# A change to a kernel

A Trainium2 kernel in Tile. Each change is traced through the code before it is run; then its result is given, and at the end why.

## The inputs

From the reference program:

~~~python
D_MODEL = 1024
BATCH = 1
SEQ = 512
DEPTH = 1
DEC_BATCH = 1
DEC_SEQ = 512
PAST_LEN = 128
MIX_WIDTH = D_MODEL
RET_WIDTH = MIX_WIDTH // 2
SSM_WIDTH = MIX_WIDTH - RET_WIDTH
RET_HEADS = 4
RET_HEAD_DIM = RET_WIDTH // RET_HEADS
RET_CHUNK = 128
ROPE_BASE = 10000.0
SSM_GROUP = 16
SSM_GROUPS = SSM_WIDTH // SSM_GROUP
SSM_STATE = 64
DT_MIN = 1e-3
DT_MAX = 1e-1
D_FF = 2816
CONV_WIDTH = 3
EPS = 1e-6
IN_WIDTH = 4 * RET_WIDTH + SSM_WIDTH
kernel_name = "hybrid_retention_s5_encoder"
_drawn_inputs = setup_inputs
def setup_inputs(seed: int = 0) -> dict:
    key = jax.random.key(seed)
    ks = jax.random.split(key, 24)
    f32 = jnp.float32
    nrm = lambda k, s, sc: jax.random.normal(k, s, f32) * sc
    n_idx = jnp.arange(SSM_STATE, dtype=f32)
    sdir = (DEPTH, 2, SSM_GROUPS)
    return {
        "x_prompt": jax.random.normal(ks[0], (BATCH, SEQ, D_MODEL), f32),
        "x_sample": jax.random.normal(ks[1], (DEC_BATCH, DEC_SEQ, D_MODEL), f32),
        "norm_mix": 1.0 + nrm(ks[2], (DEPTH, D_MODEL), 0.02),
        "w_in": nrm(ks[3], (DEPTH, D_MODEL, IN_WIDTH), D_MODEL ** -0.5),
        "ret_gn_gain": 1.0 + nrm(ks[4], (DEPTH, RET_WIDTH), 0.02),
        "s5_lambda_re": -0.5 + nrm(ks[5], sdir + (SSM_STATE,), 0.01),
        "s5_lambda_im": math.pi * n_idx + nrm(ks[6], sdir + (SSM_STATE,), 0.01),
        "s5_log_dt": jax.random.uniform(ks[7], sdir, f32, math.log(DT_MIN), math.log(DT_MAX)),
        "s5_B_re": nrm(ks[8], sdir + (SSM_STATE, SSM_GROUP), (2 * SSM_GROUP) ** -0.5),
        "s5_B_im": nrm(ks[9], sdir + (SSM_STATE, SSM_GROUP), (2 * SSM_GROUP) ** -0.5),
        "s5_C_re": nrm(ks[10], sdir + (SSM_GROUP, SSM_STATE), SSM_STATE ** -0.5),
        "s5_C_im": nrm(ks[11], sdir + (SSM_GROUP, SSM_STATE), SSM_STATE ** -0.5),
        "s5_D": nrm(ks[12], (DEPTH, SSM_WIDTH), 1.0),
        "s5_glu_w": nrm(ks[13], (DEPTH, SSM_WIDTH, SSM_WIDTH), SSM_WIDTH ** -0.5),
        "s5_glu_b": nrm(ks[14], (DEPTH, SSM_WIDTH), 0.01),
        "w_out": nrm(ks[15], (DEPTH, MIX_WIDTH, D_MODEL), MIX_WIDTH ** -0.5),
        "norm_ffn": 1.0 + nrm(ks[16], (DEPTH, D_MODEL), 0.02),
        "w_up": nrm(ks[17], (DEPTH, D_MODEL, 2 * D_FF), D_MODEL ** -0.5),
        "conv_w": nrm(ks[18], (DEPTH, CONV_WIDTH, 2 * D_FF), CONV_WIDTH ** -0.5),
        "conv_b": nrm(ks[19], (DEPTH, 2 * D_FF), 0.01),
        "w_down": nrm(ks[20], (DEPTH, D_FF, D_MODEL), D_FF ** -0.5),
        "norm_final": 1.0 + nrm(ks[21], (D_MODEL,), 0.02),
    }
def setup_inputs(seed=0):
    import zlib
    import numpy as np
    out = dict(_drawn_inputs(seed))
    spreads = {}
    factors = {'norm_mix': 2.988,
     'ret_gn_gain': 6.801,
     's5_lambda_re': 200.0,
     's5_C_im': 110.152,
     's5_glu_b': 189.086,
     'norm_ffn': 10.848,
     'conv_b': 21.665,
     'norm_final': 20.689,
     's5_lambda_im': 39.32,
     's5_log_dt': 40.664,
     's5_B_re': 55.352,
     's5_B_im': 52.728,
     's5_C_re': 64.0}
    for name, (base, spread) in spreads.items():
        noise = np.random.default_rng([zlib.crc32(name.encode()), seed]).standard_normal(out[name].shape)
        drawn = base * np.exp(spread * noise) if base else spread * noise
        out[name] = __import__('jax').numpy.asarray(drawn.astype(out[name].dtype))
    for name, factor in factors.items():
        out[name] = (out[name] * factor).astype(out[name].dtype)
    return out
~~~

## The kernel

This version passes the check below. Parts that the changes do not touch are left out, as marked.

~~~python
import math
from contextlib import ExitStack
import numpy as np
import concourse.bass as bass
import concourse.tile as tile
from concourse import mybir
from concourse._compat import with_exitstack
F32 = mybir.dt.float32
F32R = mybir.dt.float32r
I32 = mybir.dt.int32
AF = mybir.ActivationFunctionType
ALU = mybir.AluOpType
PSUM = bass.MemoryType.PSUM
DRAM = bass.MemoryType.DRAM
P = 128
NK = 8
NT = 1024
NH = 4
NG = 32
NF = 22
EPS = 1e-6
SX = 64
XD = 2 * NG * SX
RSQRT_MAGIC = 1597463007.0
RND = 12582912.0
# ... lines 26 to 31 left out
INV_PI = 0.3183098861837907
def with_free(ap, offset, dims):
    return bass.AP(tensor=ap.tensor, offset=ap.offset + offset, ap=[list(ap.ap[0])] + [list(d) for d in dims])
@with_exitstack
def trunk_kernel(ctx: ExitStack, tc: tile.TileContext, xT, w_in, w_out, w_up, w_dn, w_glu, vec, s5p, s5d, cst, gain, outT):
    nc = tc.nc
    V, A, G, T = nc.vector, nc.scalar, nc.gpsimd, nc.tensor
    cp = ctx.enter_context(tc.tile_pool(name="cp", bufs=1))
    wp = ctx.enter_context(tc.tile_pool(name="wp", bufs=2))
    gp = ctx.enter_context(tc.tile_pool(name="gp", bufs=GSLOTS))
    pp = ctx.enter_context(tc.tile_pool(name="pp", bufs=1, space=PSUM))
    dp = ctx.enter_context(tc.tile_pool(name="dp", bufs=1, space=DRAM))
    ctx.enter_context(tc.manual_schedule(engines={mybir.EngineType.PE}))
    def slot(dt, name):
        return gp.tile([P, NT], dt, tag="g", name=name)
    def bank(tag, name):
        return pp.tile([P, 512], F32, tag="pb", name=name, bufs=8)
    def mm(out, lhsT, rhs, start, stop):
        T.matmul(out, lhsT, rhs, start=start, stop=stop, skip_group_check=True)
    def mm3(out, aH, aL, bH, bL, start, stop):
        mm(out, aH, bH, start, False)
        mm(out, aH, bL, False, False)
        mm(out, aL, bH, False, stop)
    def tt(out, a, b, op, eng=None):
        (eng or V).tensor_tensor(out=out, in0=a, in1=b, op=op)
    def ts(out, a, s1, op0, s2=None, op1=None):
        if s2 is None:
            V.tensor_scalar(out=out, in0=a, scalar1=s1, scalar2=None, op0=op0)
        else:
            V.tensor_scalar(out=out, in0=a, scalar1=s1, scalar2=s2, op0=op0, op1=op1)
    def stt(out, a, s, b, op0, op1):
        V.scalar_tensor_tensor(out=out, in0=a, scalar=s, in1=b, op0=op0, op1=op1)
    def act(out, a, func=AF.Copy, **kw):
        A.activation(out=out, in_=a, func=func, **kw)
    def hs(h, n=P):
        return slice(h * n, (h + 1) * n)
    def wsplit(raw, name, low=None, alloc=None):
        wH = alloc(F32R, f"{name}_H") if alloc else wp.tile([P, NT], F32R, tag="wH", name=f"{name}_H")
        wL = alloc(F32R, f"{name}_L") if alloc else wp.tile([P, NT], F32R, tag="wL", name=f"{name}_L")
        act(wH, raw)
        tt(wL, raw, wH[:, :].bitcast(F32), ALU.subtract, low or G)
        return wH, wL
    def wload(src, name):
        raw = wp.tile([P, NT], F32, tag="raw", name=f"{name}_r")
        nc.sync.dma_start(out=raw, in_=src)
        return raw
    def wchunk(src, name, low=None, alloc=None):
        return wsplit(wload(src, name), name, low, alloc)
    def rsqrt(dst, src, scale, tmp=None, v=None, t=None):
        if tmp is not None:
            v = tmp.tile(list(dst.shape), F32, tag="rs_v", name="rs_v", bufs=2)[:, :]
            t = tmp.tile(list(dst.shape), F32, tag="rs_t", name="rs_t", bufs=2)[:, :]
        ts(v, src, scale, ALU.mult, EPS, ALU.add)
        ts(dst.bitcast(I32), v.bitcast(I32), -0.5, ALU.mult, RSQRT_MAGIC, ALU.add)
        for _ in range(3):
            tt(t, dst, dst, ALU.mult)
            stt(t, t, -0.5, v, ALU.mult, ALU.mult)
            stt(dst, t, 1.5, dst, ALU.add, ALU.mult)
    vecs = cp.tile([P, VEC_COLS], F32, name="vecs")
    ident = cp.tile([P, P], F32, name="ident")
    ones = cp.tile([P, P], F32, name="ones")
    A.dma_start(out=vecs, in_=vec)
    V.memset(ones, 1.0)
    first_act = cp.tile([P, 1], F32, name="first_act")
    act(first_act, ones[:, 0:1])
    gmix, gffn, gfin = vecs[:, 0:8], vecs[:, 8:16], vecs[:, 16:24]
    glub = vecs[:, 24:28]
    cw = vecs[:, 28:28 + 132].rearrange("p (j f) -> p j f", j=3)
    cb = vecs[:, 160:204]
    hglub = cp.tile([P, 4], F32, name="hglub")
    rr = cp.tile([P, 16], F32, name="rr")
    hr = cp.tile([P, 8], F32, name="hr")
    gains = cp.tile([P, 512], F32, name="gains")
    v_sp = dp.tile([4, P, 2, 512], F32, name="v_sp")
    g_sp = dp.tile([4, P, 2, 512], F32, name="g_sp")
    z_sp = dp.tile([16, NG, 240], F32, name="z_sp")
    c_sp = dp.tile([2, 4, P, 8, P], F32, name="c_sp")
    s5 = ExitStack()
    s1 = s5.enter_context(tc.tile_pool(name="s1", bufs=1))
    early = ExitStack()
    pq = early.enter_context(tc.tile_pool(name="pq", bufs=1))
    xH, xL = [], []
    sqs = slot(F32, "sqs")
    xraw = {}
    def load_x(kf):
        raw = pq.tile([P, NT], F32, tag="xraw", name=f"x{kf}_r", bufs=4)
        nc.sync.dma_start(out=raw, in_=xT[kf])
        xraw[kf] = raw
    def split_x(kf):
        raw = xraw[kf]
        h, lo_ = slot(F32R, f"x{kf}_H"), slot(F32R, f"x{kf}_L")
        act(h, raw, scale=gmix[:, kf:kf + 1])
        stt(lo_, raw, gmix[:, kf:kf + 1], h[:, :].bitcast(F32), ALU.mult, ALU.subtract)
        xH.append(h)
        xL.append(lo_)
    def square_x(kf):
        raw = xraw.pop(kf)
        if kf == 0:
            act(sqs, raw, AF.Square)
        else:
            sq = pq.tile([P, NT], F32, tag="sq", name=f"sq{kf}", bufs=2)
            act(sq, raw, AF.Square)
            tt(sqs, sqs, sq, ALU.add, G)
    def x_block(t, kind, b):
        if kind == "u":
            return t[:, :].rearrange("p (s i) -> p s i", i=8)[:, :, b]
        return t[:, hs(b)]
    wi, wg = {}, {}
    def need_w(j, part):
        if j == 10:
            if 0 not in wg:
                wg[0] = wchunk(w_glu[0], "wg0")
        elif (j, part) not in wi:
            wi[j, part] = wchunk(w_in[2 * j + part], f"wi{j}_{part}", V if j == 0 else None)
    def project(j, kind, evac, hook=None):
        banks = [bank("pm", f"pj{j}_{b}") for b in range(4)]
        for kf in range(NK):
            if hook:
                hook(kf)
            if kf == 0:
                need_w(j, 0)
                need_w(j, 1)
            if kf == 4:
                need_w(j + 1, 0)
            wH, wL = wi[j, kf // 4]
            cs = hs(kf % 4, 256)
            for b in range(8):
                out = banks[b // 2][:, hs(b % 2, 256)]
                mm3(out, x_block(xH[kf], kind, b), x_block(xL[kf], kind, b), wH[:, cs], wL[:, cs],
                    kf == 0 and b % 2 == 0, kf == NK - 1)
            yield 2.62
        del wi[j, 0], wi[j, 1]
        if j < 9:
            need_w(j + 1, 1)
        for b in range(8):
            evac(b, banks[b // 2][:, hs(b % 2, 256)])
            if b % 2:
                yield 0.0
    u_all = []
    def evac_u(hh):
        def f(i, ps):
            if i == 0:
                u_all.extend(slot(F32, f"u_all{2 * hh + n}") for n in range(2))
            if i % 2 or hh == 0:
                for n in range(2):
                    act(u_all[2 * hh + n][:, :].rearrange("p (g i c) -> p g i c", g=8, i=8)[:, :, 7 - i, :],
                        ps[:, hs(n)].rearrange("p (g c) -> p g c", g=8), scale=rr[:, i:i + 1])
            else:
                for n in range(2):
                    ts(u_all[2 * hh + n][:, :].rearrange("p (g i c) -> p g i c", g=8, i=8)[:, :, 7 - i, :],
                       ps[:, hs(n)].rearrange("p (g c) -> p g c", g=8), rr[:, i:i + 1], ALU.mult)
        return f
    def spill(dst, t, b, hh):
        for m in range(2):
            nc.sync.dma_start(out=dst[b // 2 - 1 + m, :, :, hs(hh, 256)],
                              in_=t[:, hs(m, 512)].rearrange("p (b f) -> p b f", b=2))
    def evac_v(hh):
        stage = [None]
        def f(b, ps):
            if b % 4 == 0:
                stage[0] = slot(F32, f"vst{hh}{b}")
            act(stage[0][:, hs(b % 4, 256)], ps, scale=rr[:, 8 + b:9 + b])
            if b % 4 == 3:
                spill(v_sp, stage[0], b, hh)
        return f
    def evac_g(hh):
        stage = [None, None]
        def f(b, ps):
            if b % 4 == 0:
                stage[0], stage[1] = slot(F32, f"gst{hh}{b}"), slot(F32, f"gth{hh}{b}")
            t, th_ = stage[0][:, hs(b % 4, 256)], stage[1][:, hs(b % 4, 256)]
            act(th_, ps, AF.Tanh, scale=hr[:, b:b + 1])
            stt(t, ps, hr[:, b:b + 1], gains[:, hs(hh, 256)], ALU.mult, ALU.mult)
            stt(t, th_, 1.0, t, ALU.add, ALU.mult)
            if b % 4 == 3:
                spill(g_sp, stage[0], b, hh)
        return f
    rot = {}
    rpool = []
    def evac_rot(kind, hh):
        def f(b, ps):
            rp, trigr = rpool
            if (kind, b) not in rot:
                rot[kind, b] = rp.tile([P, 512], F32, tag="rot", name=f"rot_{kind}{b}", bufs=17)
            t1 = rp.tile([P, 256], F32, tag="rt1", name=f"rt1_{kind}{b}{hh}", bufs=2)
            t2 = rp.tile([P, 256], F32, tag="rt2", name=f"rt2_{kind}{b}{hh}", bufs=2)
            swp = with_free(ps, 64, [[128, 2], [-64, 2], [1, 64]])
            cc = with_free(trigr[:, b, 0:64], 0, [[0, 4], [1, 64]])
            ss = with_free(trigr[:, b, 64:192], 0, [[0, 2], [64, 2], [1, 64]])
            tt(t1[:, :].rearrange("p (h d) -> p h d", h=4), ps.rearrange("p (h d) -> p h d", h=4), cc, ALU.mult)
            tt(t2[:, :].rearrange("p (h x d) -> p h x d", h=2, x=2), swp, ss, ALU.mult)
            tt(rot[kind, b][:, hs(hh, 256)], t1[:, :], t2[:, :], ALU.add, G)
        return f
    NS = 2 * NG
    NJ = 9
# ... lines 227 to 229 left out
    def s5_params():
        par = pq.tile([P, 3 * NS], F32, name="par")
        A.dma_start(out=par, in_=s5p[:, 0:3 * NS])
        bst = []
        def load_bc():
            for j, n in enumerate(("b_re", "b_im", "c_re", "c_im")):
                bst.append(slot(F32, n))
                nc.sync.dma_start(out=bst[j], in_=s5p[:, 3 * NS + j * NT:3 * NS + (j + 1) * NT])
        def sm(name):
            return pq.tile([P, NS], F32, tag=name, name=name)
        def horner(out, x, coefs):
            ts(out, x, coefs[0], ALU.mult)
            yield
            for c in coefs[1:]:
                stt(out, out, c, x, ALU.add, ALU.mult)
                yield
        def nearest(out, x, m):
            ts(out, x, m, ALU.mult)
            yield
            ts(out, out, RND, ALU.add)
            yield
            ts(out, out, RND, ALU.subtract)
            yield
        def exp_parts(x, hi_, kf, r, e):
            ts(x, x, -87.0, ALU.max, hi_, ALU.min)
            yield
            yield from nearest(kf, x, LOG2E)
            stt(r, kf, -LN2_HI, x, ALU.mult, ALU.add)
            yield
            stt(r, kf, -LN2_LO, r, ALU.mult, ALU.add)
            yield
            yield from horner(e, r, [1.0 / 5040, 1.0 / 720, 1.0 / 120, 1.0 / 24, 1.0 / 6, 0.5, 1.0])
        def pow2(p, k):
            ts(p, k, 127.0, ALU.add, 8388608.0, ALU.mult)
            return p[:, :].bitcast(F32)
        def both(*gens):
            gens = list(gens)
            while gens:
                for g in list(gens):
                    try:
                        next(g)
                    except StopIteration:
                        gens.remove(g)
                    else:
                        yield
        lre, lim, ldt = par[:, 0:NS], par[:, NS:2 * NS], par[:, 2 * NS:3 * NS]
        kf, r, e = sm("kf"), sm("r"), sm("e")
        qi = pq.tile([P, NS], I32, name="qi")
# ... lines 278 to 292 left out
        def magnitude():
            yield from exp_parts(xr, 0.0, kf, r, e)
            q3 = pow2(qi, kf)
            yield
            tt(em1, e, q3, ALU.mult)
            yield
            ts(k2, q3, 1.0, ALU.subtract)
            yield
            tt(mag, em1, q3, ALU.add)
            yield
            tt(em1, em1, k2, ALU.add)
            yield
# ... lines 305 to 325 left out
        def denominator():
            tt(den, lre, lre, ALU.mult)
            yield
            tt(t0, lim, lim, ALU.mult)
            yield
            tt(den, den, t0, ALU.add)
            yield
            V.reciprocal(out=den, in_=den)
            yield
        yield from both(angle(), magnitude(), denominator())
        load_bc()
        PR = pq.tile([P, NJ, NS], F32, name="PR")
        PI = pq.tile([P, NJ, NS], F32, name="PI")
        tq = pq.tile([P, 4, NS], F32, name="tq")
        tq2 = pq.tile([P, 4, NS], F32, name="tq2")
# ... lines 341 to 384 left out
        Vp = s1.tile([P, NS, NJ], F32, name="Vp")
        Wp = s1.tile([P, NS, NJ], F32, name="Wp")
        for d in range(2):
            gs = slice(d * NG, (d + 1) * NG)
            def src(x, rows):
                a = x[rows, :, gs]
                if d == 0:
                    return with_free(a, 0, [[1, NG], [NS, NJ]])
                return with_free(a, (NJ - 1) * NS, [[1, NG], [-NS, NJ]])
# ... lines 394 to 397 left out
        a8r = s1.tile([P, NS, 2], F32, name="a8r")
        a8i = s1.tile([P, NS, 2], F32, name="a8i")
# ... lines 400 to 405 left out
        def as3(t):
            return t[:, :].rearrange("p (g c) -> p g c", c=16)
# ... lines 408 to 417 left out
    def s5_main():
        Vp, Wp, bbr, bbi, c_re, c_im = (s5t[n] for n in ("Vp", "Wp", "bbr", "bbi", "c_re", "c_im"))
        sp = s5.enter_context(tc.tile_pool(name="sp", bufs=1))
        bcat = sp.tile([P, NT + 16], F32, name="bcat")
# ... lines 422 to 424 left out
        Dd = sp.tile([P, 128], F32, name="Dd")
        nc.sync.dma_start(out=Dd, in_=s5d)
        X = sp.tile([P, 2 * XD], F32, name="X")
# ... lines 428 to 430 left out
        def powers(coef_a, coef_b, gd0, j0, nj, name, eng):
            out = sp.tile([P, 4, nj, 16], F32, tag=f"pw{nj}", name=name, bufs=4)
            tmp = sp.tile([P, 4, nj, 16], F32, tag=f"pt{nj}", name=name + "t", bufs=1)
            o, t = out[:, :, :, :], tmp[:, :, :, :]
            ca, cb_ = (with_free(c[:, gd0 * 16:gd0 * 16 + 1], 0, [[16, 4], [0, nj], [1, 16]]) for c in (coef_a, coef_b))
            va, vb = (with_free(v[:, gd0, j0:j0 + 1], 0, [[NJ, 4], [1, nj], [0, 16]]) for v in (Vp, Wp))
            tt(o, ca, va, ALU.mult, eng)
            tt(t, cb_, vb, ALU.mult, eng)
            tt(o, o, t, ALU.add, eng)
            return out
        U = []
        def u_transposes():
            for n in range(8):
                if n % 2 == 0:
                    U.append(slot(F32, f"U{n // 2}"))
                ps = bank("ps", f"pu{n}")
                for j in range(4):
                    T.transpose(ps[:, hs(j)], u_all[n // 2][:, (n % 2) * 512 + j * P:(n % 2) * 512 + (j + 1) * P], ident)
                act(U[n // 2][:, hs(n % 2, 512)], ps)
                yield
        def Ug(g):
            return U[g // 8][:, hs(g % 8)]
        def s_pieces():
            pcs = [(d, n) for n in range(8) for d in range(2)]
            bp, ls = {}, {}
            def tr(k):
                d, n = pcs[k]
                pt = bank("ps", f"pbt{d}{n}")
                for j in range(4):
                    T.transpose(pt[:, hs(j)], bp[k][:, j, :, :].rearrange("p a b -> p (a b)"), ident)
                ls[k] = sp.tile([P, 512], F32, tag="ls", name=f"ls{d}{n}", bufs=2)
                act(ls[k], pt)
            def sm_(k):
                d, n = pcs[k]
                px = bank("ps", f"px{d}{n}")
                for j in range(4):
                    mm(px[:, hs(j)], ls[k][:, hs(j)], Ug(4 * n + j), j == 0, True)
                act(Xv[:, d, 4 * n:4 * n + 4, :, (1 - d):(64 - d)],
                    px[:, :].rearrange("p (g s k) -> p g s k", g=4, s=2)[:, :, :, d:63 + d])
# ... lines 470 to 478 left out
        def scan():
            def xs(rows, f, b):
                a = X[rows, f:f + 1]
                return with_free(a, 0, [[XD + b - f, 2], [SX, NS]])
            full = slice(0, P)
            ar, ai = (x[:, :, :].rearrange("p (d g) s -> p d (g s)", d=2) for x in (s5t["a8r"], s5t["a8i"]))
            for s in range(1, 63):
                t1 = sp.tile([P, 2, NS], F32, tag="t1", name=f"t1_{s}", bufs=2)
                t2 = sp.tile([P, 2, NS], F32, tag="t2", name=f"t2_{s}", bufs=2)
# ... lines 488 to 493 left out
        def taps():
            for b in range(4):
                cpw = {}
                for n in range(2):
# ... lines 498 to 503 left out
                    if n == 0:
                        pz = bank("ps", f"pz{b}")
                    for j in range(4):
                        g = 8 * b + 4 * n + j
                        q_, x_ = (g % 8) // 2, g % 2
                        rows = slice(32 * q_, 32 * q_ + 32)
                        mm(pz[rows, x_ * 240:x_ * 240 + 128], bcat[:, 512 + g * 16:512 + g * 16 + 32],
                           cpw[n, 1][:, j, 1:9, :].rearrange("p a b -> p (a b)"), x_ == 0, False)
                        mm(pz[rows, x_ * 240 + 112:x_ * 240 + 240], bcat[:, g * 16:g * 16 + 32],
                           cpw[n, 0][:, j, 0:8, :].rearrange("p a b -> p (a b)"), False, True)
                Z = sp.tile([P, 480], F32, tag="z", name=f"Z{b}", bufs=1)
                act(Z, pz[:, 0:480])
# ... lines 516 to 521 left out
        def y_load(n):
            toep = slot(F32, f"toep{n}")
            for i in range(8):
                nc.sync.dma_start(out=toep[16 * i:16 * i + 16, :].rearrange("p (g w) -> p g w", g=8),
                                  in_=z_sp[:, 8 * n:8 * n + 8, 16 * i:16 * i + 128])
            cl = []
            for d in range(2):
                t = slot(F32, f"cy{d}{n}")
                nc.sync.dma_start(out=t[:, :].rearrange("p (g w) -> p g w", g=8), in_=c_sp[d, n])
                cl.append(t)
            s5t["y", n] = toep, cl
        def y_out():
            prev = None
            def transposes(n, ysb):
                yt = slot(F32, f"yT{n}")
                for m in range(2):
                    pt = bank("ps", f"pyt{n}{m}")
                    for j in range(4):
                        T.transpose(pt[:, hs(j)], ysb[:, hs(4 * m + j)], ident)
                    V.tensor_copy(out=yt[:, :].rearrange("p (s i) -> p i s", i=8)[:, 4 * m:4 * m + 4, :],
                                  in_=pt[:, :].rearrange("p (i s) -> p i s", i=4))
                yT.append(yt)
            for n in range(4):
                toep, cl = s5t.pop(("y", n))
# ... lines 546 to 548 left out
                for m in range(2):
                    py = bank("ps", f"py{n}{m}")
                    for j in range(4):
                        g = 8 * n + 4 * m + j
                        out = py[:, hs(j)]
                        mm(out, Ug(g), toep[:, hs(4 * m + j)], j == 0, False)
                        for d in range(2):
                            mm(out, Xv[:, d, g, :, :].rearrange("p s k -> p (s k)"), cl[d][:, hs(4 * m + j)], False, d == 1)
                    act(ysb[:, :].rearrange("p (i g c) -> p g i c", g=8, i=8)[:, 4 * m:4 * m + 4],
                        py[:, :].rearrange("p (g i c) -> p g i c", g=4, i=8), AF.Gelu_apprx_tanh)
                    yield
                if prev:
                    transposes(*prev)
                prev = (n, ysb)
            yield
            transposes(*prev)
        return u_transposes, s_pieces, scan, taps, y_load, y_out
    clock = [0.0]
    def main_stream():
        def first(kf):
            if kf + 4 < NK:
                load_x(kf + 4)
            if kf + 1 < NK:
                split_x(kf + 1)
            if kf < NK - 1:
                square_x(kf)
            if kf == NK - 2:
                square_x(NK - 1)
        warm = bank("ps", "warm")
        for _ in range(T_WARM):
            mm(warm[:, 0:P], ones, ones, True, True)
        raw0 = wp.tile([P, NT], F32, tag="raw", name="wi0_0_r")
        nc.sync.dma_start(out=raw0[:, 0:256], in_=w_in[0, :, 0:256])
        load_x(0)
        nc.sync.dma_start(out=raw0[:, 256:NT], in_=w_in[0, :, 256:NT])
        for kf in range(1, 4):
            load_x(kf)
        w0 = [wp.tile([P, NT], F32R, tag="w" + n, name="wi0_0_" + n) for n in "HL"]
        def first_w(c):
            act(w0[0][:, c], raw0[:, c])
            tt(w0[1][:, c], raw0[:, c], w0[0][:, c].bitcast(F32), ALU.subtract)
        first_w(slice(0, 256))
        split_x(0)
        first_w(slice(256, NT))
        wi[0, 0] = w0
        g0_ = project(0, "u", evac_u(0), hook=first)
        for kf in range(NK - 1):
            yield next(g0_)
        pr = bank("ps", "pr")
        for i in range(8):
            mm(pr[:, i:i + 1], x_block(sqs, "u", i), ones[:, 0:1], i == 0, True)
            mm(pr[:, 8 + i:9 + i], x_block(sqs, "c", i), ones[:, 0:1], False, True)
        rsqrt(rr[:, :], pr[:, 0:16], 1.0 / NT, cp)
        ts(hr, rr[:, 8:16], 0.5, ALU.mult)
        yield from g0_
        u_done.append(0)
        yield from project(1, "u", evac_u(1))
        u_done.append(1)
        for hh in range(2):
            yield from project(2 + hh, "c", evac_g(hh))
        for hh in range(2):
            yield from project(4 + hh, "c", evac_v(hh))
        yield from project(6, "c", lambda b, ps: pend.append((b, ps)))
    pend = []
    def s5_stream():
        yield 0.0
        A.dma_start(out=ident, in_=cst[:, 0:P])
        ts(hglub, glub, 0.5, ALU.mult)
        t = 0.0
        for _ in s5_params():
            t += T_PAR
            yield t
        A.dma_start(out=gains, in_=gain)
        early.close()
        u_tr, s_p, scan, taps, y_load, y_out = s5_main()
        gens, sps = u_tr(), s_p()
        streams.append((max(t, clock[0]), taps_stream(taps)))
        k = 0
        for half, t0 in ((0, T_U0), (1, T_U1)):
            t = max(t, t0)
            while half not in u_done:
                yield t
                t = clock[0] + 0.1
            for _ in range(4):
                next(gens)
                clock[0] += 0.44
                t += 0.5
                yield t
            while k < (11 if half == 0 else 19):
                next(sps)
                clock[0] += 1.3
                k += 1
# ... lines 641 to 643 left out
        for _ in scan():
            t += T_SC
            yield t
        while not taps_done:
# ... lines 648 to 651 left out
        for _ in y_out():
            clock[0] += 3.0
            t += T_Y
            yield t
    taps_done, u_done = [], []
    def taps_stream(taps):
        t = clock[0]
        for _ in taps():
            t += T_TC
            yield t
        taps_done.append(1)
    streams = [(0.0, s5_stream())]
    todo = main_stream()
    more = True
    while more or streams:
        if more:
            cost = next(todo, None)
            if cost is None:
                more = False
            else:
                clock[0] += cost
        while True:
            due = [x for x in streams if not more or x[0] <= clock[0]]
            if not due:
                break
            it = min(due, key=lambda x: x[0])
            streams.remove(it)
            nt = next(it[1], None)
            if nt is not None:
                streams.append((nt, it[1]))
    s5.close()
    ret = ExitStack()
    rp = ret.enter_context(tc.tile_pool(name="rp", bufs=1))
    trig = slot(F32, "trig")
    nc.sync.dma_start(out=trig[:, 0:768], in_=cst[:, 128:896])
    trigr = rp.tile([P, 8, 192], F32, name="trigr")
    for b in range(8):
        ts(trigr[:, b, :], trig[:, hs(b % 4, 192)], rr[:, 8 + b:9 + b], ALU.mult)
    dmask = rp.tile([P, 512], F32, name="dmask")
    xi = slot(F32, "xi")
    zt_ = rp.tile([P, 12], F32, name="zt_")
# ... lines 693 to 695 left out
    def hview(t):
        return t.rearrange("p (h n) -> p h n", h=NH)
    def bh(cols):
        return with_free(cols, 0, [[1, NH], [0, P]])
    def rtile(tag, bufs, name, dt=F32):
        return rp.tile([P, 512], dt, tag=tag, name=name, bufs=bufs)
    ev = evac_rot("k", 0)
    for b, ps in pend:
        ev(b, ps)
    vch, Rst = {}, {}
    def load_v(s):
        for c2 in range(2):
            vt = slot(F32, f"vt{s}{c2}")
            nc.sync.dma_start(out=vt, in_=v_sp[2 * s + c2].rearrange("p b f -> p (b f)"))
            vch[s, 2 * c2], vch[s, 2 * c2 + 1] = vt[:, 0:512], vt[:, 512:1024]
    def kv_states(s):
        if True:
            Rs = [slot(F32, f"R{s}{n}") for n in range(3)]
            prev = {}
            for n in range(3):
                for tag, zc, order in (("f", 0, [0, 1, 2, 3]), ("b", 4, [3, 2, 1, 0])):
# ... lines 717 to 719 left out
                    if n:
                        dec = rtile("misc", 2, f"dec{tag}{s}{c}")
                        tt(hview(dec[:, :]), hview(prev[tag]), bh(zt_[:, 8:12]), ALU.mult, G)
                    yield
                    pk = bank("ps", f"pk{tag}{s}{c}")
                    for h in range(NH):
                        mm(pk[:, hs(h)], kz[:, hs(h)], vch[s, c][:, hs(h)], h == 0, True)
# ... lines 727 to 733 left out
        yield
    def run(*gens):
        for g in gens:
            for _ in g:
                pass
    catH, catL = [None] * 8, [None] * 8
    yH, yL = [], []
    def glu_split(n):
        if True:
            h_, l_ = slot(F32R, f"y{n}_H"), slot(F32R, f"y{n}_L")
            act(h_, yT[n])
            tt(l_, yT[n][:, :], h_[:, :].bitcast(F32), ALU.subtract, G if n % 2 else V)
            yH.append(h_)
            yL.append(l_)
# ... lines 748 to 752 left out
        wH, wL = wg[o // 2]
        oo = o % 2
        catH[4 + o], catL[4 + o] = slot(F32R, f"cat{4 + o}_H"), slot(F32R, f"cat{4 + o}_L")
        for hf in range(2):
# ... lines 757 to 766 left out
    wo, pwo = {}, {}
# ... lines 768 to 771 left out
    for kf, _ in enumerate(project(9, "c", evac_rot("q", 1))):
# ... lines 773 to 779 left out
        for j, kind in enumerate("qk"):
# ... lines 781 to 793 left out
    def stage_b(b):
        qk_t, qf, qb = rt[b]
        pst = bank("ps", f"pst{b}")
        for h in range(NH):
            mm(pst[:, hs(h)], qk_t[1][:, hs(h)], qk_t[0][:, hs(h)], h == 0, True)
        st = rtile("st", 2, f"st{b}")
        tt(st[:, :], pst[:, :], dmask[:, :], ALU.mult)
        rt[b] = st, qf, qb
    osb, ssq, rsq, gts = {}, {}, {}, {}
    def stage_c(b):
        s, c = divmod(b, 4)
        st, qf, qb = rt.pop(b)
        if b % 2 == 0:
            ssq[b // 2] = rp.tile([P, 8], F32, tag="ss", name=f"ss{b}", bufs=2)
        osb[b] = rtile("rot", 17, f"osb{b}")
        gts[b] = rtile("rot", 17, f"gt{b}")
        nc.sync.dma_start(out=gts[b], in_=g_sp[b // 2][:, b % 2, :])
        po = bank("ps", f"po{b}")
        for h in range(NH):
            mm(po[:, hs(h)], st[:, hs(h)], vch[s, c][:, hs(h)], h == 0, False)
            if qf is not None:
                mm(po[:, hs(h)], qf[:, hs(h)], Rst[s, "f", c][:, hs(h)], False, qb is None)
            if qb is not None:
                mm(po[:, hs(h)], qb[:, hs(h)], Rst[s, "b", c][:, hs(h)], False, True)
        oc = osb[b]
        V.tensor_copy(out=oc, in_=po)
        junk = rtile("misc", 2, f"junk{b}")
        for h in range(NH):
            act(junk[:, hs(h)], po[:, hs(h)], AF.Square, accum_out=ssq[b // 2][:, 4 * (b % 2) + h:4 * (b % 2) + h + 1])
    def stage_d(s):
        rsq[s] = rp.tile([P, 8], F32, tag="rs", name=f"rs{s}", bufs=2)
        rsqrt(rsq[s][:, :], ssq[s][:, :], 1.0 / P, rp)
    def stage_e(b):
        s, c = divmod(b, 4)
        oc = osb[b]
        gt = gts[b]
        if b % 2:
            for h in range(NH):
                act(oc[:, hs(h)], oc[:, hs(h)], scale=rsq[b // 2][:, 4 * (b % 2) + h:4 * (b % 2) + h + 1])
            tt(oc, oc[:, :], gt[:, :], ALU.mult, G)
            return
        for h in range(NH):
            stt(oc[:, hs(h)], oc[:, hs(h)], rsq[b // 2][:, 4 * (b % 2) + h:4 * (b % 2) + h + 1], gt[:, hs(h)], ALU.mult, ALU.mult)
    def stage_f(b):
        oc = osb[b]
        pt = bank("pm", f"prt{b}")
        for h in range(NH):
            T.transpose(pt[:, hs(h)], oc[:, hs(h)], ident)
        for h in range(NH):
            act(catH[h][:, hs(b)], pt[:, hs(h)])
            tt(catL[h][:, hs(b)], pt[:, hs(h)], catH[h][:, hs(b)].bitcast(F32), ALU.subtract)
# ... lines 845 to 850 left out
    def out_mm(o, kbs):
        wH, wL = wo[o]
        for hf in range(2):
            fs = hs(hf, 512)
            if (o, hf) not in pwo:
                pwo[o, hf] = bank("pm", f"pw{o}{hf}")
            for kb in kbs:
                mm3(pwo[o, hf], wH[:, hs(kb)], wL[:, hs(kb)], catH[kb][:, fs], catL[kb][:, fs], kb == 4, kb == 3)
    for step in range(9):
        if step < 8:
            stage_a(step)
        if 0 <= step - 1 < 8:
            stage_b(step - 1)
        next(kvs, None)
        if step > 1:
            stage_c(step - 2)
            next(kvs, None)
        if step in (3, 5, 7):
            stage_d(step // 2 - 1)
            stage_e(step - 3)
            stage_e(step - 2)
        if step in (5, 6, 7, 8):
            stage_f(step - 5)
    wo[1] = wchunk(w_out[1], "wo1")
    stage_c(7)
    stage_d(3)
# ... lines 877 to 884 left out
    ret.close()
    g2 = ctx.enter_context(tc.tile_pool(name="g2", bufs=G2SLOTS))
    def slot2(dt, name):
        return g2.tile([P, NT], dt, tag="g2", name=name)
    acc, x2H, x2L = [], [], []
    def token_rsqrt(sq, name, hf):
        pr = bank("ps", f"pr{name}{hf}")
        for i in range(4):
            mm(pr[:, i:i + 1], sq[:, hs(4 * hf + i)], ones[:, 0:1], i == 0, True)
        rt_ = cp.tile([P, 4], F32, tag="rt", name=f"rt{name}{hf}", bufs=2)
        rsqrt(rt_[:, :], pr[:, 0:4], 1.0 / NT, cp)
        rb = []
        for i in range(4):
            rb.append(cp.tile([P, P], F32, tag="rb", name=f"rb{name}{hf}{i}", bufs=4))
            ts(rb[i], ones, rt_[:, i:i + 1], ALU.mult)
        yield
        pb = bank("ps", f"pb{name}{hf}")
        for i in range(4):
            mm(pb[:, hs(i)], rb[i], ident, i == 0, True)
        yield pb
    upw = {}
    sq2 = slot(F32, "sq2")
    for o in range(8):
        xr_ = wload(xT[o], f"xr{o}")
        if o == 7:
            upw[0] = wchunk(w_up[0], "wu0")
        if 0 < o < 7:
            wo[o + 1] = wchunk(w_out[o + 1], f"wo{o + 1}")
        out_mm(o, range(4) if o < 2 else [4, 5, 6, 7, 0, 1, 2, 3])
        acc.append(slot(F32, f"acc{o}"))
        alloc = slot2 if o < G2SLOTS // 2 else slot
        h_, l_ = alloc(F32R, f"x2_{o}_H"), alloc(F32R, f"x2_{o}_L")
        x2H.append(h_)
        x2L.append(l_)
        for hf in range(2):
            fs = hs(hf, 512)
            tt(acc[o][:, fs], pwo[o, hf][:, :], xr_[:, fs], ALU.add)
        act(h_, acc[o], scale=gffn[:, o:o + 1])
        stt(l_, acc[o], gffn[:, o:o + 1], h_[:, :].bitcast(F32), ALU.mult, ALU.subtract)
        if o == 0:
            act(sq2, acc[o], AF.Square)
        else:
            sq = slot(F32, f"sqo{o}")
            act(sq, acc[o], AF.Square)
            tt(sq2[:, :], sq2[:, :], sq[:, :], ALU.add, G)
    R2 = slot(F32, "R2")
    ups = [x for f in range(NF) for x in (f, NF + f)]
    def up_mm(n):
        fb = ups[n]
        wH, wL = upw.pop(n)
        if n % 4 in (1, 2):
            down_load(2 * (n // 4) + n % 4 - 1)
        if n + 1 < len(ups):
            upw[n + 1] = wchunk(w_up[ups[n + 1]], f"wu{ups[n + 1]}")
        pz = [bank("pm", f"pz{fb}{hf}") for hf in range(2)]
        for hf in range(2):
            fs = hs(hf, 512)
            for kb in range(8):
                mm3(pz[hf], wH[:, hs(kb)], wL[:, hs(kb)], x2H[kb][:, fs], x2L[kb][:, fs], kb == 0, kb == 7)
        return fb, pz
    def conv(fb, pz):
        z = slot(F32, f"z{fb}")
        c = slot(F32, f"c{fb}")
        for hf in range(2):
            tt(z[:, hs(hf, 512)], pz[hf][:, :], R2[:, hs(hf, 512)], ALU.mult)
        act(c, z, AF.Identity, scale=cw[:, 1, fb:fb + 1], bias=cb[:, fb:fb + 1])
        yield c
        c2, z2 = (t[:, :].rearrange("p (s t) -> p s t", s=2) for t in (c, z))
        stt(c2[:, :, 1:], z2[:, :, :-1], cw[:, 0, fb:fb + 1], c2[:, :, 1:], ALU.mult, ALU.add)
        stt(c2[:, :, :-1], z2[:, :, 1:], cw[:, 2, fb:fb + 1], c2[:, :, :-1], ALU.mult, ALU.add)
        if fb < NF:
            cval[fb] = c
            return
        yield
        act(c, c, AF.Gelu_apprx_tanh)
        yield
        cv = cval.pop(fb - NF)
        tt(cv, cv[:, :], c[:, :], ALU.mult)
        aH, aL = slot(F32R, f"a{fb}_H"), slot(F32R, f"a{fb}_L")
        act(aH, cv)
        yield
        tt(aL, cv[:, :], aH[:, :].bitcast(F32), ALU.subtract)
        acts[fb - NF] = aH, aL
    cval = {}
    acts = {}
    dnw = {}
    def down_load(fb):
        raw = slot(F32, f"wd{fb}_r")
        nc.sync.dma_start(out=raw, in_=w_dn[fb])
        dnw[fb] = wsplit(raw, f"wd{fb}", None, slot)
    def down(j, hf, side=None, after=None):
        fs = hs(hf, 512)
        for o in range(8):
            pd = bank("ps", f"pd{j}{o}{hf}")
            for n in range(2):
                wH, wL = dnw[2 * j + n]
                aH, aL = acts[2 * j + n]
                mm3(pd, wH[:, hs(o)], wL[:, hs(o)], aH[:, fs], aL[:, fs], n == 0, n == 1)
            tt(acc[o][:, fs], pd[:, :], acc[o][:, fs], ALU.add)
            if after:
                after(o)
            if side and o > 0:
                next(side, None)
    R2h = [token_rsqrt(sq2, "2", hf) for hf in range(2)]
    prev = None
    for n in range(2 * NF):
        fb, pz = up_mm(n)
        if n == 0:
            for g_ in R2h:
                next(g_)
        if n == 1:
            for hf in range(2):
                act(R2[:, hs(hf, 512)], next(R2h[hf]))
        if prev:
            run(conv(*prev))
        prev = (fb, pz)
        if n % 4 == 0 and 0 < n < 2 * NF - 4:
            for hf in range(2):
                down(n // 4 - 1, hf)
    cg = conv(*prev)
    for hf in range(2):
        down(9, hf, cg)
    run(cg)
    def final(q):
        qs = hs(q, 256)
        sq3 = slot(F32, f"sq3{q}")
        pr = bank("ps", f"pf{q}")
        for o in range(8):
            if o == 0:
                act(sq3[:, 0:256], acc[o][:, qs], AF.Square)
            elif o < 7:
                sq = sq3[:, 256 + 256 * (o % 2):512 + 256 * (o % 2)]
                act(sq, acc[o][:, qs], AF.Square)
                tt(sq3[:, 0:256], sq3[:, 0:256], sq, ALU.add)
            else:
                act(sq3[:, 768:NT], acc[o][:, qs], AF.Square)
            if o < 7:
                yield
        mm(pr[:, 0:256], ones, sq3[:, 0:256], True, False)
        mm(pr[:, 0:256], ones, sq3[:, 768:NT], False, True)
        R3 = slot(F32, f"R3{q}")
        rsqrt(R3[:, 0:256], pr[:, 0:256], 1.0 / NT, None, R3[:, 256:512], R3[:, 512:768])
        for o in range(8):
            act(acc[o][:, qs], acc[o][:, qs], scale=gfin[:, o:o + 1])
        yield
        yield
        for o in range(8):
            tt(acc[o][:, qs], acc[o][:, qs], R3[:, 0:256], ALU.mult, G if o in (2, 4, 7) else V)
            nc.sync.dma_start(out=outT[o, :, qs], in_=acc[o][:, qs])
            yield
    fin = []
    for q in range(4):
        qs = hs(q, 256)
        cur = final(q)
        for o in range(8):
            pd = bank("ps", f"pe{o}{q}")
            for n in range(2):
                wH, wL = dnw[20 + n]
                aH, aL = acts[20 + n]
                mm3(pd[:, 0:256], wH[:, hs(o)], wL[:, hs(o)], aH[:, qs], aL[:, qs], n == 0, n == 1)
            tt(acc[o][:, qs], pd[:, 0:256], acc[o][:, qs], ALU.add)
            for g_ in fin:
                next(g_, None)
            if o > 0:
                next(cur, None)
        fin.append(cur)
    for g_ in fin:
        run(g_)
T_WARM = 14
T_PAR = 0.33
T_U0 = 36.0
T_U1 = 48.0
T_SP = 2.0
T_SC = 1.3
T_TC = 5.0
T_Y = 3.0
GSLOTS = 26
G2SLOTS = 16
VEC_COLS = 204
def _consts():
    f = np.float32
    n = np.arange(P)
    c = np.zeros((P, 2444), f)
    c[:, 0:128] = np.eye(P, dtype=f)
    inv = (f(10000.0) ** (-np.arange(64, dtype=f) / f(64))).astype(f)
    t = (np.arange(4)[None, :] * P + n[:, None]).astype(f)
    ang = t[:, :, None] * inv[None, None, :]
    sn = np.sin(ang)
    c[:, 128:896] = np.concatenate([np.cos(ang), -sn, sn], -1).reshape(P, 768)
    lg = np.log1p(-2.0 ** (-5.0 - np.arange(NH)))
    sc = 128.0 ** -0.5
    diff = np.abs(n[:, None] - n[None, :])
    c[:, 896:1408] = (np.exp(lg[None, :, None] * diff[:, None, :]) * sc).reshape(P, 512)
    c[:, 1408:1920] = np.exp(lg[:, None] * (n + 1.0)[None, :]).reshape(1, 512)
    c[:, 1920:2432] = np.exp(lg[:, None] * (128.0 - n)[None, :]).reshape(1, 512)
    c[:, 2432:2436] = np.exp(lg[None, :] * (127.0 - n)[:, None]) * sc
    c[:, 2436:2440] = np.exp(lg[None, :] * n[:, None]) * sc
    c[:, 2440:2444] = np.exp(lg * 128.0)[None, :]
    return c
def _arrange(a):
    c = np.ascontiguousarray
    x = np.concatenate([a["x_prompt"], a["x_sample"]], 0)
    x = x.reshape(NT, NK, P).transpose(1, 2, 0)
    w = a["w_in"][0].reshape(2, 4, P, 10, 256)
    w = w.transpose(3, 0, 2, 1, 4)
    order = [8, 9, 6, 7, 4, 5, 2, 3, 0, 1]
    w_in = w[order].reshape(20, P, NT)
    def tiles(m, nb):
        return m.reshape(-1, P, nb, P).transpose(2, 1, 0, 3).reshape(nb, P, -1)
    w_glu = tiles(a["s5_glu_w"][0], 4).reshape(2, 2, P, 512).transpose(0, 2, 1, 3).reshape(2, P, NT)
    def col(v, n):
        return v.reshape(n, P).T
# ... lines 1097 to 1099 left out
    def dup(m):
        return np.concatenate([m, m], 0)
    def lam(m):
        return dup(m[0].transpose(2, 0, 1).reshape(64, 64))
    ldt = np.broadcast_to(a["s5_log_dt"][0].reshape(1, 64), (P, 64))
    bb = [dup(a[n][0].transpose(2, 0, 1, 3).reshape(64, NT)) for n in ("s5_B_re", "s5_B_im")]
    cc = [dup(a[n][0].transpose(3, 0, 1, 2).reshape(64, NT)) for n in ("s5_C_re", "s5_C_im")]
    s5p = np.concatenate([lam(a["s5_lambda_re"]), lam(a["s5_lambda_im"]), ldt] + bb + cc, 1)
    s5d = np.zeros((4, 32, 4, 2, 16), np.float32)
# ... lines 1109 to 1111 left out
    return {
        "xT": c(x), "w_in": c(w_in), "w_out": c(tiles(a["w_out"][0], 8)), "w_up": c(tiles(a["w_up"][0], 44)),
        "w_dn": c(a["w_down"][0].reshape(NF, P, NT)), "w_glu": c(w_glu), "vec": c(vec), "s5p": c(s5p),
        "s5d": c(s5d.reshape(P, 128)), "cst": _consts(),
        "gain": c(np.broadcast_to(a["ret_gn_gain"][0][None, :], (P, 512))),
    }
def kernel(**inputs):
    import concourse.bacc as _bacc
    from concourse.bass_utils import run_bass_kernel_spmd as _run
    arrays = _arrange({k: np.asarray(v) for k, v in inputs.items()})
    nc = _bacc.Bacc("TRN2", target_bir_lowering=False, num_devices=1)
    args = [nc.dram_tensor(f"in_{n}", v.shape, mybir.dt.from_np(v.dtype), kind="ExternalInput").ap()
            for n, v in arrays.items()]
    args.append(nc.dram_tensor("out_T", (NK, P, NT), F32, kind="ExternalOutput").ap())
    with tile.TileContext(nc, schedule_with_timeline_sim=True) as tc:
        trunk_kernel(tc, *args)
    r = _run(nc, [{f"in_{n}": v for n, v in arrays.items()}], core_ids=[0])
    y = r.results[0]["out_T"].reshape(NT, 2, 512).transpose(1, 2, 0)
    return np.ascontiguousarray(y[0:1]), np.ascontiguousarray(y[1:2])
~~~

## The check

Each version is built for the chip and then run in the instruction-level simulator with its race detector on. The run must end, and the outputs must be finite and agree with the reference within bounds. A version can fail by a data race, a semaphore race, a deadlock, NaN or inf, wrong values, a read of memory that it has not written, or a refusal by the build. The simulator fills memory that was never written with NaN and refuses most reads of bytes that still belong to an earlier tile. Tile gives a tile its slot at its first write; tiles of one tag take their slots in the order in which the code first writes them, while other ready work may be reordered; a deadlock over slots is found when the kernel is built.

## Change 1, to the kernel above

~~~diff
--- before.py
+++ after.py
@@ -143,8 +143,8 @@
                 wg[0] = wchunk(w_glu[0], "wg0")
         elif (j, part) not in wi:
             wi[j, part] = wchunk(w_in[2 * j + part], f"wi{j}_{part}", V if j == 0 else None)
-    def project(j, kind, evac, hook=None):
-        banks = [bank("pm", f"pj{j}_{b}") for b in range(4)]
+    def project(j, kind, evac, hook=None, mid=None):
+        banks = []
         for kf in range(NK):
             if hook:
                 hook(kf)
@@ -156,6 +156,10 @@
             wH, wL = wi[j, kf // 4]
             cs = hs(kf % 4, 256)
             for b in range(8):
+                if kf == 0 and b % 2 == 0:
+                    banks.append(bank("pm", f"pj{j}_{b // 2}"))
+                if kf == 0 and b == 4 and mid:
+                    mid()
                 out = banks[b // 2][:, hs(b % 2, 256)]
                 mm3(out, x_block(xH[kf], kind, b), x_block(xL[kf], kind, b), wH[:, cs], wL[:, cs],
                     kf == 0 and b % 2 == 0, kf == NK - 1)
@@ -592,17 +596,21 @@
         first_w(slice(256, NT))
         wi[0, 0] = w0
         g0_ = project(0, "u", evac_u(0), hook=first)
-        for kf in range(NK - 1):
+        for kf in range(NK):
             yield next(g0_)
-        pr = bank("ps", "pr")
-        for i in range(8):
-            mm(pr[:, i:i + 1], x_block(sqs, "u", i), ones[:, 0:1], i == 0, True)
-            mm(pr[:, 8 + i:9 + i], x_block(sqs, "c", i), ones[:, 0:1], False, True)
-        rsqrt(rr[:, :], pr[:, 0:16], 1.0 / NT, cp)
-        ts(hr, rr[:, 8:16], 0.5, ALU.mult)
+        def token_scale():
+            pr = bank("ps", "pr")
+            for i in range(8):
+                mm(pr[:, i:i + 1], x_block(sqs, "u", i), ones[:, 0:1], i == 0, True)
+                mm(pr[:, 8 + i:9 + i], x_block(sqs, "c", i), ones[:, 0:1], False, True)
+            rsqrt(rr[:, :], pr[:, 0:16], 1.0 / NT, cp)
+            ts(hr, rr[:, 8:16], 0.5, ALU.mult)
+        g1_ = project(1, "u", evac_u(1), mid=token_scale)
+        need_w(1, 1)
+        yield next(g1_)
         yield from g0_
         u_done.append(0)
-        yield from project(1, "u", evac_u(1))
+        yield from g1_
         u_done.append(1)
         for hh in range(2):
             yield from project(2 + hh, "c", evac_g(hh))
@@ -909,7 +917,7 @@
         if o == 7:
             upw[0] = wchunk(w_up[0], "wu0")
         if 0 < o < 7:
-            wo[o + 1] = wchunk(w_out[o + 1], f"wo{o + 1}")
+            wo[o + 1] = wchunk(w_out[o + 1], f"wo{o + 1}", V if o == 1 else None)
         out_mm(o, range(4) if o < 2 else [4, 5, 6, 7, 0, 1, 2, 3])
         acc.append(slot(F32, f"acc{o}"))
         alloc = slot2 if o < G2SLOTS // 2 else slot
@@ -1001,52 +1009,69 @@
         if n % 4 == 0 and 0 < n < 2 * NF - 4:
             for hf in range(2):
                 down(n // 4 - 1, hf)
-    cg = conv(*prev)
-    for hf in range(2):
-        down(9, hf, cg)
-    run(cg)
+    run(conv(*prev))
+    def last_mm(pd, o, cs, fbs, start, stop):
+        for fb in fbs:
+            wH, wL = dnw[fb]
+            aH, aL = acts[fb]
+            mm3(pd, wH[:, hs(o)], wL[:, hs(o)], aH[:, cs], aL[:, cs], start and fb == fbs[0], stop and fb == fbs[-1])
     def final(q):
         qs = hs(q, 256)
         sq3 = slot(F32, f"sq3{q}")
-        pr = bank("ps", f"pf{q}")
         for o in range(8):
-            if o == 0:
-                act(sq3[:, 0:256], acc[o][:, qs], AF.Square)
-            elif o < 7:
-                sq = sq3[:, 256 + 256 * (o % 2):512 + 256 * (o % 2)]
-                act(sq, acc[o][:, qs], AF.Square)
-                tt(sq3[:, 0:256], sq3[:, 0:256], sq, ALU.add)
-            else:
-                act(sq3[:, 768:NT], acc[o][:, qs], AF.Square)
-            if o < 7:
-                yield
-        mm(pr[:, 0:256], ones, sq3[:, 0:256], True, False)
-        mm(pr[:, 0:256], ones, sq3[:, 768:NT], False, True)
-        R3 = slot(F32, f"R3{q}")
-        rsqrt(R3[:, 0:256], pr[:, 0:256], 1.0 / NT, None, R3[:, 256:512], R3[:, 512:768])
+            sq = sq3[:, 0:256] if o == 0 else sq3[:, 768:NT] if o == 7 else sq3[:, hs(1 + o % 2, 256)]
+            act(sq, acc[o][:, qs], AF.Square)
+            if 0 < o < 7:
+                tt(sq3[:, 0:256], sq3[:, 0:256], sq, ALU.add, G)
+            yield
+        yield
+        pr = bank("ps", f"pr3{q}")
+        for i in range(2):
+            mm(pr[:, i:i + 1], sq3[:, hs(i)], ones[:, 0:1], i == 0, False)
+        for i in range(2):
+            mm(pr[:, i:i + 1], sq3[:, hs(6 + i)], ones[:, 0:1], False, True)
+        rt_ = cp.tile([P, 2], F32, tag="rt3", name=f"rt3{q}", bufs=2)
+        rsqrt(rt_[:, :], pr[:, 0:2], 1.0 / NT, cp)
+        rb = []
+        for i in range(2):
+            rb.append(cp.tile([P, P], F32, tag="rb", name=f"rb3{q}{i}", bufs=4))
+            ts(rb[i], ones, rt_[:, i:i + 1], ALU.mult)
         for o in range(8):
             act(acc[o][:, qs], acc[o][:, qs], scale=gfin[:, o:o + 1])
-        yield
-        yield
+            if o % 4 == 3:
+                yield
+        pb = bank("ps", f"pb3{q}")
+        for i in range(2):
+            mm(pb[:, hs(i)], rb[i], ident, i == 0, True)
+        R3 = sq3[:, 256:512]
+        act(R3, pb[:, 0:256])
         for o in range(8):
-            tt(acc[o][:, qs], acc[o][:, qs], R3[:, 0:256], ALU.mult, G if o in (2, 4, 7) else V)
+            if o in (2, 4, 7):
+                tt(acc[o][:, qs], acc[o][:, qs], R3, ALU.mult, G)
+            else:
+                tt(acc[o][:, qs], pb[:, 0:256], acc[o][:, qs], ALU.mult)
             nc.sync.dma_start(out=outT[o, :, qs], in_=acc[o][:, qs])
-            yield
-    fin = []
-    for q in range(4):
-        qs = hs(q, 256)
+            if o % 4 == 3:
+                yield
+    h0 = hs(0, 512)
+    pds = [bank("ps", f"pe{o}") for o in range(8)]
+    for o in range(8):
+        last_mm(pds[o], o, h0, (18, 19), True, False)
+    fin = [final(0), final(1)]
+    for o in range(8):
+        last_mm(pds[o], o, h0, (20, 21), False, True)
+        tt(acc[o][:, h0], pds[o][:, :], acc[o][:, h0], ALU.add)
+        for g_ in fin:
+            next(g_, None)
+    for q in (2, 3):
         cur = final(q)
         for o in range(8):
             pd = bank("ps", f"pe{o}{q}")
-            for n in range(2):
-                wH, wL = dnw[20 + n]
-                aH, aL = acts[20 + n]
-                mm3(pd[:, 0:256], wH[:, hs(o)], wL[:, hs(o)], aH[:, qs], aL[:, qs], n == 0, n == 1)
-            tt(acc[o][:, qs], pd[:, 0:256], acc[o][:, qs], ALU.add)
+            last_mm(pd[:, 0:256], o, hs(q, 256), (18, 19, 20, 21), True, True)
+            tt(acc[o][:, hs(q, 256)], pd[:, 0:256], acc[o][:, hs(q, 256)], ALU.add)
+            next(cur)
             for g_ in fin:
                 next(g_, None)
-            if o > 0:
-                next(cur, None)
         fin.append(cur)
     for g_ in fin:
         run(g_)
@@ -1055,9 +1080,9 @@
 T_U0 = 36.0
 T_U1 = 48.0
 T_SP = 2.0
-T_SC = 1.3
+T_SC = 1.37
 T_TC = 5.0
-T_Y = 3.0
+T_Y = 3.6
 GSLOTS = 26
 G2SLOTS = 16
 VEC_COLS = 204
~~~

### Trace

1. Hunks in order.
- `project`: `banks` fills lazily at kf 0, and a `mid` callback runs at b == 4 (PSUM tag "pb", 8 slots).
- `main_stream`: all eight kf trips of project 0 come first, then project 1's kf 0 with `token_scale` inside it, then project 0's evacuations; `need_w(1, 1)` is explicit.
- `wo[2]`'s low part is made on V.
- Tail: `down(9)` is gone; chunks 18 to 21 go through `last_mm`; `final` forms a per-token rsqrt and broadcasts it through PE (tags "g", "pb", "rb", new "rt3").
- `T_SC` and `T_Y` grow, moving where scan and y_out are emitted.

2. Lazy banks in project 0. At kf 0, b = 0, 2, 4, 6 append pj0_0 to pj0_3, and `banks[b // 2]` exists when used. The start flag `kf == 0 and b % 2 == 0` clears the bank, and the odd b finds clear bits in columns 256 to 511 and overwrites. The Trainium skill's PSUM page says a group without the first flag does exactly that. Flags are unchanged.

3. Bank count around project 1. First writes run warm, pj0_0 to pj0_3, pj1_0, pj1_1, pr, pj1_2, pj1_3. The pj1_2 `tile()` call precedes `mid`, but its first write follows pr's. Warm through pr fills 8. pj1_2 can take warm's bank, since warm has only its earlier matmuls. pj1_3 needs another bank: is it held by something later on PE? pr is read only by `ts(v, src, scale, ...)` on V, whose inputs are pr's matmuls, earlier on PE. Its release therefore needs nothing after pj1_3. The pj0 banks need rr, likewise available by then. No cycle.

4. Who writes rr before `evac_u(0)`? `yield next(g1_)` runs project 1's kf 0 including `mid()`, so `rsqrt(rr...)` and `ts(hr...)` are traced before `yield from g0_` traces the evacuations. sqs gets its last addition from `square_x(NK - 1)` in hook kf 6, before. Hook kf 7 meets no condition. Tile orders the reads from those earlier writes.

5. Weights. wi[1,0] is made at project 0's kf 4, replacing wi[0,0]. Its slot frees after kf 3. `need_w(1, 1)` comes after kf 7 has been traced, so wi[0,1]'s last reader is already on PE. When g0_ resumes it deletes wi[0,0] and wi[0,1] only, and its own `need_w(1, 1)` finds the key. Project 1 at kf 4 reads `wi[1, 1]`, present. With two slots per tag this has the same rotation as one project following another.

6. Clock. Project 0 plus project 1 still yield 16 times 2.62, about 41.9. u_done 0 moves from about 21.0 to 23.6, below T_U0 = 36, so `max(t, t0)` still governs half 0. Scan goes from 62 × 1.3 = 80.6 to 62 × 1.37 = 84.9, and y_out is spread by 0.6 per piece. Parts of s5_stream, scan and y_out are left out, so the exact "g" interleaving cannot be formed. The printed y_out uses short-lived "ps" banks, and the four banks held by `pend` leave four for it. This leaves a residual slot risk, not a finding.

7. `wo[2]` on V: SBUF fp32 raw minus SBUF wH into an F32R tile. The first weight already takes that path with V. Legal.

8. Coverage of the down product. In-loop `down` runs for n = 4, 8, ..., 36, j = 0 to 8, chunks 0 to 17. `down_load` at n = 37, 38, 41, 42 makes 18 to 21. acts[21] comes from `run(conv(*prev))`, now before any `last_mm`. Half 0 uses (18, 19) then (20, 21); quarters 2 and 3 use all four. Columns 0:512, 512:768 and 768:1024 cover everything once.

9. Eight `pds` banks at once. All earlier banks have readers already traced (conv and down), so all 8 free. First pass: start on chunk 18 only. Second pass: `start` False, adding onto set bits of the same bank. No other matmul touches those banks between. Each is freed by its `tt`. pr30 comes only after q = 2 has begun, so nothing needs a ninth bank during the pass.

10. Tag "g" at the tail. acc 8, dnw 18–21 H and L 8, acts 18–21 8: 24. During conv of block 43: acc 8, R2, dnw 8, acts 18–20 6, one cval, z, c: 26, exactly full. Its aH then follows z's and R2's release, by V and ACT work already traced. Then sq3_0 and sq3_1 make 26 again. sq3_2 needs a slot: does its holder depend on it?

11. sq3_2 is first written at q = 2, o = 0 by ACT. final(0) finishes at its 13th advance. Eight advances happen in the half 0 loop; at q = 2, o = 0 is the bare yield, o = 1 emits pr30, rsqrt, rb, o = 3 emits pb30 and outputs 0–3, o = 4 outputs 4–7. On PE the pe12 to pe42 products sit among these and need only banks freed by V's adds. None reads sq3_2; pr32 comes in q = 3. PE alone is in manual order; on ACT the blocked square may be passed by ready work, as the check states. sq3_0 is released, sq3_2 gets its slot. sq3_3 comes after both first quarters finished. No cycle, only a delay.

12. Generator alignment. In half 0, the o-th `next` squares acc[o] right after its `tt`; in q = 2, 3 `next(cur)` does so. All eight squares precede the bare yield and pr3. Exhausted generators get `next(g_, None)`; `cur` has at least 13 yields, so `next(cur)` cannot stop early.

13. Mathematics in `final`. o = 0 fills 0:256, o = 1–6 alternate 512:768 and 256:512 and are added on G, o = 7 fills 768:1024. pr3 sums hs(0), hs(1) and then adds hs(6), hs(7), which are 768:896 and 896:1024. Column 1's first matmul overwrites on a clear bit, and the later ones add. rt_ is per token; `rb` transposed by ident gives R3 over all partitions, tokens along the columns. R3 reuses 256:512, whose last reader is G's add for o = 6, an ordered WAR.

14. Legality. G reads R3 in SBUF only; V reads pb as its one PSUM operand; Tile serializes ACT and V on that bank. "rb" has 4 slots for two quarters; `rt3` adds tens of bytes. acc writes at 0:256 and reads at 512:768 are disjoint.

15. Forecast: the riskiest new access is sq3_2's first write with "g" full. `tt(acc[o][:, qs], acc[o][:, qs], R3, ALU.mult, G)` of final(0), which does not depend on it, closes it by releasing sq3_0. Residual doubt is a slot deadlock from the moved s5 timing. A pass is expected.

Verdict before the run: it passes the check (chance of passing: 83 in 100).

### Result

The version passed the check.

## Why change 1 passed

A near version deadlocked:

~~~text
DeadlockException: Deadlock detected!
Tile pr_546 (needed by I-547, InstMatmult from kernel.py::50) is waiting for a slot of tag 'pb' of pool 'pp' (bufs=8); all of that tag's slots are held by pj0_0_129, pj0_1_130, pj0_2_131, pj0_3_132, pj1_0_492, pj1_1_493, pj1_2_494, pj1_3_495.
Tile wi3_0_r_1397 (needed by I-1398, InstDMACopy from kernel.py::76) is waiting for a slot of tag 'raw' of pool 'wp' (bufs=2); all of that tag's slots are held by wi2_0_r_741, wi2_1_r_1034.
Tile wi2_0_H_743 (needed by I-745, InstActivation from kernel.py::65) is waiting for a slot of tag 'wH' of pool 'wp' (bufs=2); all of that tag's slots are held by wi1_0_H_337, wi1_1_H_488.
[cut]
~~~

From that version to this one:

~~~diff
--- before.py
+++ after.py
@@ -144,6 +144,6 @@
         elif (j, part) not in wi:
             wi[j, part] = wchunk(w_in[2 * j + part], f"wi{j}_{part}", V if j == 0 else None)
-    def project(j, kind, evac, hook=None):
-        banks = [bank("pm", f"pj{j}_{b}") for b in range(4)]
+    def project(j, kind, evac, hook=None, mid=None):
+        banks = []
         for kf in range(NK):
             if hook:
@@ -157,4 +157,8 @@
             cs = hs(kf % 4, 256)
             for b in range(8):
+                if kf == 0 and b % 2 == 0:
+                    banks.append(bank("pm", f"pj{j}_{b // 2}"))
+                if kf == 0 and b == 4 and mid:
+                    mid()
                 out = banks[b // 2][:, hs(b % 2, 256)]
                 mm3(out, x_block(xH[kf], kind, b), x_block(xL[kf], kind, b), wH[:, cs], wL[:, cs],
@@ -595,13 +599,14 @@
         for kf in range(NK):
             yield next(g0_)
-        g1_ = project(1, "u", evac_u(1))
+        def token_scale():
+            pr = bank("ps", "pr")
+            for i in range(8):
+                mm(pr[:, i:i + 1], x_block(sqs, "u", i), ones[:, 0:1], i == 0, True)
+                mm(pr[:, 8 + i:9 + i], x_block(sqs, "c", i), ones[:, 0:1], False, True)
+            rsqrt(rr[:, :], pr[:, 0:16], 1.0 / NT, cp)
+            ts(hr, rr[:, 8:16], 0.5, ALU.mult)
+        g1_ = project(1, "u", evac_u(1), mid=token_scale)
         need_w(1, 1)
         yield next(g1_)
-        pr = bank("ps", "pr")
-        for i in range(8):
-            mm(pr[:, i:i + 1], x_block(sqs, "u", i), ones[:, 0:1], i == 0, True)
-            mm(pr[:, 8 + i:9 + i], x_block(sqs, "c", i), ones[:, 0:1], False, True)
-        rsqrt(rr[:, :], pr[:, 0:16], 1.0 / NT, cp)
-        ts(hr, rr[:, 8:16], 0.5, ALU.mult)
         yield from g0_
         u_done.append(0)
~~~

The delicate point is the rr cycle. `evac_u(0)` scales by `rr`, `rr` needs `pr`, and `pr` needs a slot of "pb" (8). The four pj0 banks free only after `evac_u(0)`.

In the near version, project 1's whole kf 0 comes before `pr`, so first writes run warm, pj0_0 to pj0_3, pj1_0 to pj1_3. Once warm's slot is reused, the eight holders are exactly those in the message: "pj0_0_129 ... pj1_3_495", with "pr_546" waiting. PE is in manual order, so the rest of project 1, which would complete the pj1 banks, stays behind `pr`. The "raw" and "wH" waits are likely downstream: wi1_0_H and wi1_1_H are read by those later matmuls.

Here `if kf == 0 and b == 4 and mid:` calls `mid()` before the first matmul into pj1_2. Only six project banks hold slots then, so `pr` gets one even if warm still held its own. pj1_2 and pj1_3 follow, and `pr` is released by `ts(v, src, scale, ...)`, which needs nothing later on PE. Calling `bank` for pj1_2 just before `mid()` is harmless, since a slot is taken at first write. That rule comes from the check; the holders come from the message.

On a chip. No chip run of this version is shown, and a pass in the simulator leaves that open.

The trace in hindsight. The forecast was right. Step 3 decided it: one warm bank, four pj0, two pj1 and `pr` make 8, and `pr`'s release depends on nothing after pj1_3. The near run confirms this is the place that breaks. Step 6 rested partly on left-out lines of s5_stream, scan and y_out; the pass settles its slot doubt about the moved timing for this build. The pass also bears out step 11's answer to the question that step 10 asks: 24 slots plus sq3_0 and sq3_1 make 26, and sq3_2 gets its slot.

To carry over. When a matmul group is moved ahead of the evacuations that free earlier PSUM banks, count the banks already first-written when the evacuations' own input (here `pr`) needs its bank, keeping PE's fixed order in the count.
